# Moving the low-part split of the fourth weight half at three layer boundaries to GpSimd, and folding its products into the first pair's k loop

A Trainium2 kernel in raw Bass, reviewed for correctness before it was run.

## The reference

~~~python
import jax, jax.numpy as jnp
from jax import lax
import numpy as np
D_MODEL = 1024
BATCH = 1
SEQ = 256
DEPTH = 2
DEC_BATCH = 8
DEC_SEQ = 8
PAST_LEN = 2048
PAGE_SIZE = 128
PLE_DIM = 256
W_POOL = 512
POOL_WINDOWS = (2, 4, 8, 16)
N_POOL_GROUPS = 4
POOL_GROUP = W_POOL // N_POOL_GROUPS
POOL_BUF = max(POOL_WINDOWS) - 1
W_SCONV = 512
SCONV_K = 3
W_CCONV = 512
CCONV_K = 31
D_FF = 2816
N_BRANCH = 3
IN_COLS = W_POOL + 3 * W_SCONV + 2 * W_CCONV + N_BRANCH * D_MODEL
EPS = 1e-6
kernel_name = "hybrid_pool_shortconv_conformer_decoder_step"
def rmsnorm(x, g):
    xf = x.astype(jnp.float32)
    y = xf * lax.rsqrt(jnp.mean(xf * xf, axis=-1, keepdims=True) + EPS)
    return (y * g.astype(jnp.float32)).astype(x.dtype)
def layernorm(x, g, b):
    xf = x.astype(jnp.float32)
    mu = jnp.mean(xf, axis=-1, keepdims=True)
    xc = xf - mu
    y = xc * lax.rsqrt(jnp.mean(xc * xc, axis=-1, keepdims=True) + EPS)
    return (y * g.astype(jnp.float32) + b.astype(jnp.float32)).astype(x.dtype)
def swiglu(x, wg, wu, wd):
    return (jax.nn.silu(x @ wg) * (x @ wu)) @ wd
def causal_dwconv(buf, x, w):
    xp = jnp.concatenate([buf.astype(x.dtype), x], axis=1)
    c = x.shape[-1]
    out = lax.conv_general_dilated(xp, w[:, None, :].astype(x.dtype), window_strides=(1,), padding='VALID',
                                   dimension_numbers=('NWC', 'WIO', 'NWC'), feature_group_count=c)
    k = w.shape[0]
    return out, xp[:, xp.shape[1] - (k - 1):]
def pool_mixer(buf, a, pos0, pool_w, pool_scale):
    n, l, _ = a.shape
    ap = jnp.concatenate([buf.astype(a.dtype), a], axis=1)
    cs = jnp.pad(jnp.cumsum(ap.astype(jnp.float32), axis=1), ((0, 0), (1, 0), (0, 0)))
    pos = pos0 + jnp.arange(l)
    means = []
    for gi, w in enumerate(POOL_WINDOWS):
        sl = slice(gi * POOL_GROUP, (gi + 1) * POOL_GROUP)
        s = cs[:, POOL_BUF + 1:POOL_BUF + 1 + l, sl] - cs[:, POOL_BUF + 1 - w:POOL_BUF + 1 - w + l, sl]
        cnt = jnp.minimum(w, pos + 1).astype(jnp.float32)
        means.append(s / cnt[None, :, None])
    m = (jnp.concatenate(means, axis=-1) - a.astype(jnp.float32)).astype(a.dtype)
    m = m.reshape(n, l, N_POOL_GROUPS, POOL_GROUP)
    y = jnp.einsum('blgc,gcd->blgd', m, pool_w).reshape(n, l, W_POOL)
    return y * pool_scale, ap[:, ap.shape[1] - POOL_BUF:]
def mixer(u, bpool, bsc, bcf, pos0, P, i):
    n, l, _ = u.shape
    z = u @ P['w_in'][i]
    o = 0
    a = z[..., o:o + W_POOL]; o += W_POOL
    v = z[..., o:o + W_SCONV]; o += W_SCONV
    bg = z[..., o:o + W_SCONV]; o += W_SCONV
    cg = z[..., o:o + W_SCONV]; o += W_SCONV
    ga = z[..., o:o + W_CCONV]; o += W_CCONV
    gg = z[..., o:o + W_CCONV]; o += W_CCONV
    gates = jax.nn.sigmoid(z[..., o:].reshape(n, l, N_BRANCH, D_MODEL))
    ya, nb_pool = pool_mixer(bpool, a, pos0, P['pool_w'][i], P['pool_scale'][i])
    cv, nb_sc = causal_dwconv(bsc, cg * v, P['sc_conv'][i])
    yb = bg * cv
    glu = ga * jax.nn.sigmoid(gg)
    cc, nb_cf = causal_dwconv(bcf, glu, P['cf_conv'][i])
    yc = jax.nn.silu(layernorm(cc + P['cf_conv_b'][i], P['cf_ln_g'][i], P['cf_ln_b'][i]))
    m = (gates[:, :, 0] * (ya @ P['w_pool_out'][i])
         + gates[:, :, 1] * (yb @ P['w_sc_out'][i])
         + gates[:, :, 2] * (yc @ P['w_cf_out'][i]))
    return m @ P['w_o'][i], nb_pool, nb_sc, nb_cf
def trunk(x, p, bpool, bsc, bcf, pos0, P):
    h = x
    npool, nsc, ncf = [], [], []
    for i in range(DEPTH):
        f = swiglu(rmsnorm(h, P['g_f1_pre'][i]), P['w_f1_gate'][i], P['w_f1_up'][i], P['w_f1_down'][i])
        h = h + 0.5 * rmsnorm(f, P['g_f1_post'][i])
        mo, a1, a2, a3 = mixer(rmsnorm(h, P['g_mix_pre'][i]), bpool[i], bsc[i], bcf[i], pos0, P, i)
        h = h + rmsnorm(mo, P['g_mix_post'][i])
        f = swiglu(rmsnorm(h, P['g_f2_pre'][i]), P['w_f2_gate'][i], P['w_f2_up'][i], P['w_f2_down'][i])
        h = h + 0.5 * rmsnorm(f, P['g_f2_post'][i])
        gate = jax.nn.sigmoid(rmsnorm(h, P['g_ple_pre'][i]) @ P['w_ple_gate'][i])
        h = h + rmsnorm((p[i] @ P['w_ple_proj'][i]) * gate, P['g_ple_post'][i])
        npool.append(a1); nsc.append(a2); ncf.append(a3)
    return rmsnorm(h, P['g_final']), jnp.stack(npool), jnp.stack(nsc), jnp.stack(ncf)
def setup_inputs(seed: int = 0) -> dict:
    key = jax.random.key(seed)
    ks = iter(jax.random.split(key, 64))
    f32 = jnp.float32
    def nrm(shape, scale=1.0):
        return jax.random.normal(next(ks), shape, f32) * scale
    def gain(shape):
        return 1.0 + 0.05 * jax.random.normal(next(ks), shape, f32)
    d = {}
    d['x_prompt'] = nrm((BATCH, SEQ, D_MODEL))
    d['x_sample'] = nrm((DEC_BATCH, DEC_SEQ, D_MODEL))
    d['p_prompt'] = nrm((DEPTH, BATCH, SEQ, PLE_DIM))
    d['p_sample'] = nrm((DEPTH, DEC_BATCH, DEC_SEQ, PLE_DIM))
    d['state_pool'] = nrm((DEPTH, DEC_BATCH, POOL_BUF, W_POOL))
    d['state_sconv'] = nrm((DEPTH, DEC_BATCH, SCONV_K - 1, W_SCONV))
    d['state_cconv'] = nrm((DEPTH, DEC_BATCH, CCONV_K - 1, W_CCONV), 0.5)
    d['g_f1_pre'] = gain((DEPTH, D_MODEL))
    d['w_f1_gate'] = nrm((DEPTH, D_MODEL, D_FF), D_MODEL ** -0.5)
    d['w_f1_up'] = nrm((DEPTH, D_MODEL, D_FF), D_MODEL ** -0.5)
    d['w_f1_down'] = nrm((DEPTH, D_FF, D_MODEL), D_FF ** -0.5)
    d['g_f1_post'] = gain((DEPTH, D_MODEL))
    d['g_mix_pre'] = gain((DEPTH, D_MODEL))
    d['w_in'] = nrm((DEPTH, D_MODEL, IN_COLS), D_MODEL ** -0.5)
    d['pool_w'] = nrm((DEPTH, N_POOL_GROUPS, POOL_GROUP, POOL_GROUP), POOL_GROUP ** -0.5)
    d['pool_scale'] = gain((DEPTH, W_POOL))
    d['w_pool_out'] = nrm((DEPTH, W_POOL, D_MODEL), W_POOL ** -0.5)
    d['sc_conv'] = nrm((DEPTH, SCONV_K, W_SCONV), SCONV_K ** -0.5)
    d['w_sc_out'] = nrm((DEPTH, W_SCONV, D_MODEL), W_SCONV ** -0.5)
    d['cf_conv'] = nrm((DEPTH, CCONV_K, W_CCONV), CCONV_K ** -0.5)
    d['cf_conv_b'] = nrm((DEPTH, W_CCONV), 0.01)
    d['cf_ln_g'] = gain((DEPTH, W_CCONV))
    d['cf_ln_b'] = nrm((DEPTH, W_CCONV), 0.01)
    d['w_cf_out'] = nrm((DEPTH, W_CCONV, D_MODEL), W_CCONV ** -0.5)
    d['w_o'] = nrm((DEPTH, D_MODEL, D_MODEL), D_MODEL ** -0.5)
    d['g_mix_post'] = gain((DEPTH, D_MODEL))
    d['g_f2_pre'] = gain((DEPTH, D_MODEL))
    d['w_f2_gate'] = nrm((DEPTH, D_MODEL, D_FF), D_MODEL ** -0.5)
    d['w_f2_up'] = nrm((DEPTH, D_MODEL, D_FF), D_MODEL ** -0.5)
    d['w_f2_down'] = nrm((DEPTH, D_FF, D_MODEL), D_FF ** -0.5)
    d['g_f2_post'] = gain((DEPTH, D_MODEL))
    d['g_ple_pre'] = gain((DEPTH, D_MODEL))
    d['w_ple_gate'] = nrm((DEPTH, D_MODEL, D_MODEL), D_MODEL ** -0.5)
    d['w_ple_proj'] = nrm((DEPTH, PLE_DIM, D_MODEL), PLE_DIM ** -0.5)
    d['g_ple_post'] = gain((DEPTH, D_MODEL))
    d['g_final'] = gain((D_MODEL,))
    return d
def reference(x_prompt, x_sample, p_prompt, p_sample, state_pool, state_sconv, state_cconv,
              g_f1_pre, w_f1_gate, w_f1_up, w_f1_down, g_f1_post,
              g_mix_pre, w_in, pool_w, pool_scale, w_pool_out, sc_conv, w_sc_out,
              cf_conv, cf_conv_b, cf_ln_g, cf_ln_b, w_cf_out, w_o, g_mix_post,
              g_f2_pre, w_f2_gate, w_f2_up, w_f2_down, g_f2_post,
              g_ple_pre, w_ple_gate, w_ple_proj, g_ple_post, g_final):
    P = dict(g_f1_pre=g_f1_pre, w_f1_gate=w_f1_gate, w_f1_up=w_f1_up, w_f1_down=w_f1_down, g_f1_post=g_f1_post,
             g_mix_pre=g_mix_pre, w_in=w_in, pool_w=pool_w, pool_scale=pool_scale, w_pool_out=w_pool_out,
             sc_conv=sc_conv, w_sc_out=w_sc_out, cf_conv=cf_conv, cf_conv_b=cf_conv_b, cf_ln_g=cf_ln_g,
             cf_ln_b=cf_ln_b, w_cf_out=w_cf_out, w_o=w_o, g_mix_post=g_mix_post,
             g_f2_pre=g_f2_pre, w_f2_gate=w_f2_gate, w_f2_up=w_f2_up, w_f2_down=w_f2_down, g_f2_post=g_f2_post,
             g_ple_pre=g_ple_pre, w_ple_gate=w_ple_gate, w_ple_proj=w_ple_proj, g_ple_post=g_ple_post,
             g_final=g_final)
    dt = x_prompt.dtype
    zp = jnp.zeros((DEPTH, BATCH, POOL_BUF, W_POOL), dt)
    zs = jnp.zeros((DEPTH, BATCH, SCONV_K - 1, W_SCONV), dt)
    zc = jnp.zeros((DEPTH, BATCH, CCONV_K - 1, W_CCONV), dt)
    y_prompt, npool_p, nsc_p, ncf_p = trunk(x_prompt, p_prompt, zp, zs, zc, 0, P)
    y_sample, npool_s, nsc_s, ncf_s = trunk(x_sample, p_sample, state_pool, state_sconv, state_cconv, PAST_LEN, P)
    return (y_prompt, y_sample, npool_p, nsc_p, ncf_p, npool_s, nsc_s, ncf_s)
_drawn_inputs = setup_inputs
def setup_inputs(seed=0):
    import zlib
    import numpy as np
    out = dict(_drawn_inputs(seed))
    spreads = {}
    factors = {'cf_conv_b': 7.31,
     'cf_ln_g': 2.829,
     'cf_ln_b': 27.532,
     'g_f2_post': 3.034,
     'g_ple_pre': 4.13,
     'pool_scale': 2.955}
    for name, (base, spread) in spreads.items():
        noise = np.random.default_rng([zlib.crc32(name.encode()), seed]).standard_normal(out[name].shape)
        drawn = base * np.exp(spread * noise) if base else spread * noise
        out[name] = __import__('jax').numpy.asarray(drawn.astype(out[name].dtype))
    for name, factor in factors.items():
        out[name] = (out[name] * factor).astype(out[name].dtype)
    return out
~~~

## The kernel before

This version passed the check below.

Parts that the change does not touch are left out, as marked.

~~~python
from contextlib import ExitStack
import concourse.bass as bass
from concourse import mybir
F32 = mybir.dt.float32
F32R = mybir.dt.float32r
ALU = mybir.AluOpType
ACT = mybir.ActivationFunctionType
P = 128
DEPTH = 2
D = 1024
DFF = 2816
W = 512
PLE = 256
SEQ, NSEQ, SLEN = 256, 8, 8
T = SEQ + NSEQ * SLEN
TPAD = 384
DT, FT, WT, PT = D // P, DFF // P, W // P, PLE // P
EPS = 1e-6
CK, SK, WMAX = 31, 3, 16
CH, SH, AH = CK - 1, SK - 1, WMAX - 1
def padded(h):
    return h + SEQ + NSEQ * (h + SLEN)
PHASES = [("f1_up", FT // 2, DT), ("f1_dn", DT // 2, FT // 2),
# ... lines 24 to 28 left out
PAIRS = {n: p for n, p, _ in PHASES}
HALF = {n: t * P for n, _, t in PHASES}
PAIR0 = {n: sum(p for _, p, _ in PHASES[:i]) for i, (n, _, _) in enumerate(PHASES)}
NPAIR = sum(PAIRS.values())
NHALF = 4 * NPAIR
HMAX = max(HALF.values())
_MOVED = [("f1_up", 4 * PAIRS["f1_up"]), ("glu", 8), ("short", 8), ("pool", 4), ("bgate", 4),
# ... lines 36 to 38 left out
NMOVED = sum(k for _, k in _MOVED)
_SQ = [("post1", DT), ("pre1", DT), ("ln", WT), ("post2", DT), ("pre2", DT),
       ("post3", DT), ("pre3", DT), ("post4", DT), ("pre4", DT)]
SQ0 = {n: sum(k for _, k in _SQ[:i]) for i, (n, _) in enumerate(_SQ)}
NSQ = sum(k for _, k in _SQ)
STAT = {n: i for i, (n, _) in enumerate(_SQ)}
NSTAT = len(_SQ)
X0 = {"b1": 0, "m": DT, "b2": 2 * DT, "b3": 3 * DT, "b4": 4 * DT}
NX = 5 * DT
XH0 = {"b1": 0, "m": DT - 1, "b2": 2 * DT - 1, "b3": 3 * DT - 2, "b4": 4 * DT - 3}
NXH = 5 * DT - 4
SIG0 = {"f1": 0, "glu": FT, "gate0": FT + WT, "gate1": FT + WT + DT, "gate2": FT + WT + 2 * DT,
        "f2": FT + WT + 3 * DT, "pg": 2 * FT + WT + 3 * DT}
NSIG = 2 * FT + WT + 4 * DT
TAPS = [(k, t) for k in range(CK) for t in (0, 1)]
TAPS[12:12] = [(0, 3)]
TAPS += [(k, 2) for k in range(CK)]
TAP_AT = {u: i for i, u in enumerate(TAPS)}
NTAP = 2 * len(TAPS)
RING3 = 4
_COLS = [("g_f1_post", DT), ("g_mix_pre", DT), ("g_mix_post", DT), ("g_f2_pre", DT), ("g_f2_post", DT),
         ("g_ple_pre", DT), ("g_ple_post", DT), ("g_next", DT), ("pool_scale", WT), ("cf_conv_b", WT),
         ("cf_ln_g", WT), ("cf_ln_b", WT), ("sc_conv", SK * WT), ("cf_conv", CK * WT)]
COL = {n: sum(k for _, k in _COLS[:i]) for i, (n, _) in enumerate(_COLS)}
NCOL = sum(k for _, k in _COLS)
FIRST_G = DEPTH * NCOL
COUNTS = FIRST_G + DT
NPAR = COUNTS + WT * AH
HISTORY = [WT * NSEQ * k for k in (CH, SH, AH)]
STATES = [WT * (NSEQ + 1) * k for k in (CH, SH, AH)]
CHUNKS = [(0, 0), (1, 0), (0, 1), (1, 1), (2, None)]
CW = D // 2
def trunk(nc, x, par, side, early, w_proj, g_rows, streams, y, states):
    with ExitStack() as ctx:
        def sb(name, cols, dt=F32, where=ctx):
            return where.enter_context(nc.sbuf_tensor(name, [P, *cols], dt))
        def sem(name):
            return ctx.enter_context(nc.semaphore(name))
# ... lines 77 to 118 left out
        ps = ctx.enter_context(nc.psum_tensor("ps", [P, 8, 512], F32))
        STATB = 7
        bc = ps[:, STATB, 64:64 + T]
        FIRST_BANKS = (4, 5, 6, 3)
        EARLY = 3
        EARLY_W = EARLY * PT * P
        PROJ = (DT - EARLY) * PT * P
# ... lines 126 to 131 left out
        PROJ_BANKS = (0, 1, 2, 4, 5, 6, 3, 2)
        PROJ_DVE = 2
        PROJ_ACT = DT - EARLY - PROJ_DVE
        POOLW_OUT = (ps[:, 5, 0:T], ps[:, 6, 0:T], bc, ps[:, 0, 0:T])
        LONG_SUM = (ps[:, 4, 0:T], ps[:, 5, 0:T], ps[:, 4, 0:T])
        SHORT_SUM = ps[:, 6, 0:T]
# ... lines 138 to 164 left out
        early_proj_in = sem("early_proj_in")
        early_proj_hi = sem("early_proj_hi")
        early_proj_split = sem("early_proj_split")
        early_dve = sem("early_dve")
        early_act = sem("early_act")
        proj_in = sem("proj_in")
        proj_hi_ready = sem("proj_hi_ready")
        proj_split = sem("proj_split")
        proj_done = sem("proj_done")
        proj_dve = sem("proj_dve")
        proj_act = sem("proj_act")
        ple_out = sem("ple_out")
        x_ready = sem("x_ready")
        gh_ready = sem("gh_ready")
        pool_sq = sem("pool_sq")
        x_lo_pool = sem("x_lo_pool")
        sig = sem("sig")
        swi = sem("swi")
        mid_ready = sem("mid_ready")
        glu_ready = sem("glu_ready")
        cv_ready = sem("cv_ready")
        tap = sem("tap")
        prod3 = sem("prod3")
        tap3 = sem("tap3")
        c3 = sem("c3")
        pstep = sem("pstep")
        pm_ready = sem("pm_ready")
        pw_split = sem("pw_split")
        pw_hi_ready = sem("pw_hi_ready")
        poolw_done = sem("poolw_done")
        ya_hi = sem("ya_hi")
# ... lines 196 to 226 left out
        SPREAD = ("post1", "post2", "post3", "pre3", "post4")
        WIDE = (None, "pre1", "ln", "pre2")
        PIECE = [slice(0, HALF["f1_up"] // 2), slice(HALF["f1_up"] // 2, HALF["f1_up"])]
        block = ctx.enter_context(nc.Block())
        def v_half(L, ph, pair, j):
            return L * NHALF + 4 * (PAIR0[ph] + pair) + j + 1
        def v_moved(L, ph, n):
            return L * NMOVED + MOVED0[ph] + n + 5
        def v_sq(L, name, m):
            return L * NSQ + (m + 1 if name is None else DT + SQ0[name] + m + 1)
        def v_f(L, n, m):
            return (L * 3 + n) * DT + m + 3
        def v_stat(L, name):
# ... lines 240 to 252 left out
        def sample(t):
            return t[:, SEQ:T].rearrange("p (s t) -> p s t", t=SLEN)
        def pad_prompt(t, hist_rows, at):
            return t[:, at:at + SEQ]
        def pad_sample(t, hist_rows, at, n=SLEN):
            return t[:, hist_rows + SEQ:].rearrange("p (s w) -> p s w", w=hist_rows + SLEN)[:, :, at:at + n]
        def part(i, buf, hist_rows, tile, at):
            row = buf[:, tile, :]
            return pad_sample(row, hist_rows, at) if i else pad_prompt(row, hist_rows, at)
        def tok(i, row):
            return sample(row) if i else prompt(row)
        STEP = [ga[:, 0, :], ga[:, 1, :], gb[:, 0, :], gb[:, 1, :]]
        CHASE_SQ = [bg[:, i, :] for i in range(WT)] + [cc[:, i, :] for i in range(WT)]
        cbuf_flat = cbuf[:, :, :].rearrange("p k w -> p (k w)")
        abuf_flat = abuf[:, :, :].rearrange("p k w -> p (k w)")
        HT = [cbuf_flat[:, i * CW:(i + 1) * CW] for i in range(4)] + [abuf_flat[:, 0:CW]]
        HT_ORDER, HT_BANK = (0, 1, 4, 2, 3), {0: 1, 1: 2, 4: 4, 2: 5, 3: 6}
        QT_BANK = (4, 5, 0, 1, 6)
        G_ROW = [hist[:, (2 if c is None else c) * CW:(3 if c is None else c + 1) * CW] for _, c in CHUNKS]
        HG = [bg[:, :, :].rearrange("p k t -> p (k t)")[:, 0:CW], cc[:, :, :].rearrange("p k t -> p (k t)")[:, 0:CW]]
        HG += [gate[:, :, :].rearrange("p k t -> p (k t)")[:, n * CW:(n + 1) * CW] for n in range(2)]
        SQ_OUT = win[:, :, :].rearrange("p k w -> p (k w)")[:, 0:CW]
        SQ_OUT_DVE = cc[:, :, :].rearrange("p k t -> p (k t)")[:, CW:2 * CW]
        LAST = DEPTH - 1
        acc, fold = pmf[:, 0:len(CHUNKS)], meanw
        sbuf_flat = sbuf[:, :, :].rearrange("p k w -> p (k w)")
        H_TAIL, Q_TAIL = [sbuf_flat[:, n * CW:(n + 1) * CW].rearrange("p (m a t) -> p m a t", m=4, a=2) for n in range(2)]
        LAST_SQ = bg[:, :, :].rearrange("p k t -> p (k t)")[:, CW:CW + TPAD]
        def tokens_of(t, tail, m, chunk):
            b, c = CHUNKS[chunk]
            if c is None:
                return tail[:, m, :, :].rearrange("p a t -> p (a t)")
            return t[:, 4 * c + m, b * P:(b + 1) * P]
        POOL_X = (2, 4, 6)
        win_flat = win[:, :, :].rearrange("p k w -> p (k w)")
        SCALED_H = {2: pmf[:, :], 4: win_flat[:, 0:T], 6: win_flat[:, T:2 * T]}
        def v_pool_x(L, n, m):
            return (L * 4 + n) * len(POOL_X) + POOL_X.index(m) + 1
        TAILED = ("post1", "post2", "post4")
        @block.sync
        def _(sp):
            def load_x(c):
                k = slice(2 * c, 2 * c + 2)
                sp.dma_start(h[:, k, :], x.rearrange("p (k t) -> p k t", t=T)[:, k, :]).then_inc(x_in[c], 16)
            def load_first(half, cols, signal):
                n = HALF["f1_up"]
                src = streams["f1_up"][half // 2, :, :].rearrange("p (h n) -> p h n", h=2)
                sp.dma_start(raw[:, half, cols], src[:, half % 2, cols]).then_inc(signal, 16)
            def load_pair(L, ph, pair):
                src = streams[ph]
                for s in range(2):
                    sp.wait_ge(w_lo, L * NHALF + 4 * (PAIR0[ph] + pair) + 2 * s + 2)
                    row = (L * PAIRS[ph] + pair) * 2 + s
                    sp.dma_start(raw[:, 2 * s:2 * s + 2, 0:HALF[ph]],
# ... lines 307 to 348 left out
            for n, i in enumerate((2, 4, 3)):
                sp.wait_ge(y_dve, n + 1)
                sp.dma_start(y[:, i * CW:(i + 1) * CW], HT[i]).then_inc(stored, 16)
            sp.wait_ge(stored, 16 * (DEPTH + 1 + len(CHUNKS)))
        @block.tensor
        def _(pe):
            WARM_SIG, WARM_ROOT, WARM_X, WARM_SQ = 10, 3, 9, 6
            WARM_FIRST, WARM_SECOND = 12, 2
            def products(out, w, n, rhs_hi, rhs_lo, start, stop):
                whi, wlo = w_hi_sb[:, w, n:n + P], w_lo_sb[:, w, n:n + P]
                pe.matmul(out, whi, rhs_hi, start=start, stop=False, skip_group_check=True)
                pe.matmul(out, whi, rhs_lo, start=False, stop=False, skip_group_check=True)
                return pe.matmul(out, wlo, rhs_hi, start=False, stop=stop, skip_group_check=True)
            def wait_half(L, ph, pair, j):
                pe.wait_ge(w_lo, v_half(L, ph, pair, j) + 4)
            def pair_of_x(L, ph, pair, moved0, between={}, stat=None, banks_free=False, xl=None, inside={}):
                for j in range(4):
                    wait_half(L, ph, pair, j)
                    if j < 3 and banks_free:
                        pass
                    else:
                        pe.wait_ge(moved, moved0 + j - 4)
                    for k in range(DT):
                        if xl is not None and j == 0:
                            pe.wait_ge(x_ready, xl + k + 1)
                        if (j, k) in inside:
                            inside[j, k](L, stat)
                        mm = products(ps[:, j, 0:T], j, k * P, x_hi[:, k, :], x_lo[:, k, :], k == 0, k == DT - 1)
                    mm.then_inc(halves_done, 1)
                    if j in between:
                        between[j](L, stat)
            def first_pair(L, ph, xl, new_hi):
                def wait_hi(k):
                    n, at, b = new_hi
                    if k == 0:
                        pe.wait_ge(x0_hi, at * 4 + n + 1)
                    else:
                        pe.wait_ge(xhi_ready, v_xhi(at, b, k))
                def with_hi(j, k):
                    w = slice(k * P, (k + 1) * P)
                    out = ps[:, FIRST_BANKS[j], 0:T]
                    pe.matmul(out, w_hi_sb[:, j, w], x_hi[:, k, :], start=k == 0, stop=False, skip_group_check=True)
                    pe.matmul(out, w_lo_sb[:, j, w], x_hi[:, k, :], start=False, stop=False, skip_group_check=True)
                def with_lo(j, k):
                    return pe.matmul(ps[:, FIRST_BANKS[j], 0:T], w_hi_sb[:, j, k * P:(k + 1) * P], x_lo[:, k, :],
                                     start=False, stop=k == DT - 1, skip_group_check=True)
                for j in range(3):
                    wait_half(L, ph, 0, j)
                for k in range(DT):
                    wait_hi(k)
                    for j in range(3):
                        with_hi(j, k)
                    if k in POOL_X:
                        pe.wait_ge(x_lo_pool, v_pool_x(new_hi[1], new_hi[0], k))
                    else:
                        pe.wait_ge(x_ready, xl + k + 1)
                    for j in range(3):
                        mm = with_lo(j, k)
                        if k == DT - 1:
                            mm.then_inc(halves_done, 1)
                wait_half(L, ph, 0, 3)
                if ph == "pg":
                    pe.wait_ge(proj_act, (L + 1) * PROJ_ACT)
                for k in range(DT):
                    if ph == "pg" and k == 5:
                        if L == LAST:
                            turn_h(0)
                            turn_h(1)
                        sums(L, "pre3")
                    mm = products(ps[:, FIRST_BANKS[3], 0:T], 3, k * P, x_hi[:, k, :], x_lo[:, k, :], k == 0, k == DT - 1)
                mm.then_inc(halves_done, 1)
            def warm(n):
                for _ in range(n):
                    pe.matmul(ps[:, 0, 0:P], ones[:, :], ones[:, :], start=True, stop=True)
            def turn_h(i):
                if CHUNKS[i][1] is None:
# ... lines 425 to 432 left out
            def turn_q(i, m):
                mm = pe.transpose(ps[:, QT_BANK[i], m * P:(m + 1) * P], tokens_of(f, Q_TAIL, m, i), ident[:, :])
                if m == 3:
                    mm.then_inc(q_turned, 1)
            def keep_warm(n, cols=T):
                for _ in range(n):
                    pe.matmul(ps[:, FIRST_BANKS[2], 0:cols], pw_hi[:, 0:P], p_hi[:, 0:cols], start=True, stop=True)
# ... lines 440 to 474 left out
            def down(L, ph, banks_left, which, n):
                with pe.Fori(0, PAIRS[ph]) as i:
                    pe.wait_ge(moved, banks_left)
                    for j in range(4):
                        g, c = j % 2, j // 2
                        wait_half(L, ph, i, j)
                        if c == 0:
                            pe.wait_ge(f_out, v_f(L, n, 2 * i + g - 2))
                        pe.wait_ge(mid_ready, L * 2 * FT + which * FT + 2 + (c + 1) * (FT // 2))
                        for k in range(FT // 2):
                            m = c * (FT // 2) + k
                            mm = products(ps[:, g, 0:T], j, k * P, mid_hi[:, m, :], mid_lo[:, m, :], m == 0, m == FT - 1)
                        mm.then_inc(halves_done, 1)
            def narrow(L, ph, kt, rhs_hi, rhs_lo):
                for j in range(4):
                    wait_half(L, ph, 0, j)
                    for c in range(2):
                        q = 2 * j + c
                        pe.wait_ge(moved, v_moved(L, ph, q) - 4)
                        for k in range(kt):
                            mm = products(ps[:, q % 4, 0:T], j, k * 2 * P + c * P, rhs_hi[:, k, :], rhs_lo[:, k, :],
                                          k == 0, k == kt - 1)
                    mm.then_inc(halves_done, 1)
            def very_first_pair():
                def with_hi(j, ks):
# ... lines 500 to 520 left out
                for j in range(4):
                    ks = range(DT // 2, DT)
                    pe.wait_ge(w_hi, j + 1)
                    with_hi(j, ks)
                    wait_half(0, "f1_up", 0, j)
                    with_lo(j, ks).then_inc(halves_done, 1)
            def last_post4():
                L = LAST
# ... lines 529 to 667 left out
        def _(act):
# ... lines 669 to 831 left out
            for L in range(DEPTH):
# ... lines 833 to 904 left out
                for pair, nxt in ((0, ("wo", 1)), (1, ("f2_up", 0))):
                    for j in range(4):
                        if (pair, j) == (0, 1):
                            act.wait_ge(early_proj_in, L * 16 + 16)
                            act.activation(early_hi, early_raw, ACT.Copy).then_inc(early_proj_hi, 1)
                        act.wait_ge(halves_done, v_half(L, "wo", pair, j) + 4)
                        if pair == 1 and j == 3:
                            last_output(ps[:, 3, 0:T], L, "post2", DT - 1, 1, "g_mix_post", (L, "f2_up", 0))
# ... lines 913 to 957 left out
            for i in range(2):
                act.wait_ge(y_act, i + 1)
                act.dma_start(y[:, i * CW:(i + 1) * CW], HG[i]).then_inc(stored, 16)
            act.wait_ge(stored, 16 * (DEPTH + 1 + len(CHUNKS)))
        @block.vector
        def _(dve):
            def split(L, ph, pair, j):
                dve.wait_ge(w_hi, v_half(L, ph, pair, j))
                n = HALF[ph]
                dve.tensor_tensor(w_lo_sb[:, j, 0:n], raw[:, j, 0:n], w_hi_sb[:, j, 0:n].bitcast(F32),
                                  ALU.subtract).then_inc(w_lo, 1)
            def add_square(L, name, m, par, src=None):
                dve.wait_ge(squared, v_sq(L, name, m))
# ... lines 971 to 988 left out
            def ple_h(i):
                c = COL["g_ple_post"] + i
                dve.scalar_tensor_tensor(h[:, i, :], STEP[i % len(STEP)], cur[:, c:c + 1], h[:, i, :], ALU.mult, ALU.add).then_inc(h_ready, 1)
            def boundary(L, n, b, post, pre, gain, nxt):
                g = COL[gain]
                before = L * 4 * DT + n * DT
                def step(i):
                    if i >= len(STEP):
                        dve.wait_ge(h_ready, before + i - len(STEP) + 1)
                    if i == DT - 1 and n < 3:
                        dve.wait_ge(f_out, v_f(L, n, i))
                    dve.tensor_tensor(STEP[i % len(STEP)], (f if n < 3 else gate)[:, i, :], bc, ALU.mult).then_inc(step_t, 1)
                def new_h(i):
                    dve.wait_ge(step_t, before + i + 1)
                    if n < 3:
                        dve.tensor_tensor(h[:, i, :], h[:, i, :], STEP[i % len(STEP)], ALU.add).then_inc(h_ready, 1)
                    else:
                        ple_h(i)
# ... lines 1007 to 1027 left out
                if n < 3:
                    dve.wait_ge(f_out, v_f(L, n, DT - 2))
                step(0)
                new_h(0)
                dve.wait_ge(h_ready, before + 1)
                if n == 2:
                    dve.wait_ge(proj_done, x_over_proj(L, 0))
                dve.tensor_scalar(x_hi[:, 0, :], h[:, 0, :], cur[:, g:g + 1], None, ALU.mult).then_inc(x0_hi, 1)
                step(1)
                new_h(1)
                x_low(0)
                for i in range(2, DT):
                    step(i)
                    new_h(i)
                    if i - 1 not in POOL_X:
                        x_low(i - 1)
                x_low(DT - 1)
                if n != 2:
                    split(*nxt, 3)
                if n == 2:
                    for m in range(5, DT):
                        dve.wait_ge(squared, v_sq(L, pre, m))
                        if m > 5:
                            dve.wait_ge(summed, v_sq(L, pre, m - 2))
                        dve.tensor_tensor(ssq[:, 0:T], CHASE_SQ[4] if m == 5 else ssq[:, 0:T], CHASE_SQ[m], ALU.add
                                          ).then_inc(summed, 5 if m == 5 else 1)
                    dve.wait_ge(summed, v_sq(L, pre, DT - 2))
                    dve.wait_ge(pool_sq, 3 * L + 3)
                    dve.tensor_tensor(ssq[:, 0:T], ssq[:, 0:T], CHASE_SQ[0], ALU.add).then_inc(summed, 1)
                    split(L, "pg", 1, 0)
                else:
                    for m in range(DT):
                        if m == DT // 2:
                            split(nxt[0], nxt[1], 1, 0)
# ... lines 1062 to 1074 left out
            def up_step(L, ph, which, nxt, pair, prev_pair, banks, split_from=0):
                for j in range(4):
                    g = j // 2
                    dve.wait_ge(halves_done, v_half(L, ph, prev_pair, j) + 4)
                    if j % 2 == 0:
                        dve.wait_ge(mid_ready, L * 2 * FT + which * FT + 2 * prev_pair + g + 1)
# ... lines 1081 to 1089 left out
            def ffn(L, up, dn, after, which, name):
                up_step(L, up, which, up, 1, 0, FIRST_BANKS, split_from=3)
                if up == "f1_up":
                    dve.wait_ge(pw_hi_ready, L * 2 + 2)
                    dve.tensor_tensor(p_lo[:, :], p_raw, p_hi[:, :].bitcast(F32), ALU.subtract).then_inc(pw_split, 1)
                    dve.tensor_tensor(pw_lo[:, :], pw_raw, pw_hi[:, :].bitcast(F32), ALU.subtract).then_inc(pw_split, 1)
                with dve.Fori(2, PAIRS[up]) as i:
                    up_step(L, up, which, up, i, i - 1, range(4))
                up_step(L, up, which, dn, 0, PAIRS[up] - 1, range(4))
                if up == "f2_up":
                    dve.wait_ge(proj_hi_ready, L + 1)
                    dve.tensor_tensor(proj_lo, proj_raw, proj_hi.bitcast(F32), ALU.subtract).then_inc(proj_split, 1)
                down_step(L, dn, 1, 0, name)
                with dve.Fori(2, PAIRS[dn]) as i:
                    down_step(L, dn, i, i - 1, name)
                down_step(L, after, 0, PAIRS[dn] - 1, name, last=True)
            def gate_step(L, ph, group, pair, nxt, sname, m0, banks=range(4), taps=(), short=False):
                for j in range(4):
                    dve.wait_ge(halves_done, v_half(L, ph, pair, j) + 4)
                    dve.wait_ge(sig, v_sig(L, sname, m0 + j - 2))
                    move(ga[:, j % 2, :], banks[j])
# ... lines 1111 to 1150 left out
            def short_gate(L, t):
                dve.wait_ge(c3, L * NC3 + 2 * SK * (t + 1))
                dve.wait_ge(moved, v_moved(L, "bgate", t))
                dve.tensor_tensor(f[:, t, :], f[:, t, :], bg[:, t, :], ALU.mult).then_inc(c3, 1)
            dve.memset(ssq[:, T:TPAD], 0.0).then_inc(w_lo, 4)
            dve.memset(ones[:, :], 1.0).then_inc(moved, 4)
            dve.memset(meanw[:, :], 1.0 / W).then_inc(const_ready, 1)
            dve.memset(eps[:, 0:1], EPS).then_inc(const_ready, 1)
            dve.memset(eps[:, 1:2], 4 * EPS).then_inc(const_ready, 1)
            def first_split(j, cols, ready, value, signal):
                dve.wait_ge(ready, value)
                dve.tensor_tensor(w_lo_sb[:, j, cols], raw[:, j, cols], w_hi_sb[:, j, cols].bitcast(F32),
                                  ALU.subtract).then_inc(signal, 1)
            for p in (0, 1):
                for c in (2 * p, 2 * p + 1):
                    for m in (2 * c, 2 * c + 1):
                        dve.wait_ge(xhi_ready, m + 1)
                        dve.scalar_tensor_tensor(x_lo[:, m, :], h[:, m, :], pars[:, FIRST_G + m:FIRST_G + m + 1],
                                                 x_hi[:, m, :].bitcast(F32), ALU.mult, ALU.subtract).then_inc(x_ready, 1)
                    if c == 2 * p:
                        first_split(0, PIECE[p], (first_hi, w_hi)[p], 1, (first_lo, w_lo)[p])
# ... lines 1172 to 1176 left out
            for L in range(DEPTH):
# ... lines 1178 to 1223 left out
                for j in range(4):
# ... lines 1225 to 1228 left out
                    if j == 1:
                        for g in range(WT):
                            dve.wait_ge(ya_hi, L * WT + g + 1)
                            c = COL["pool_scale"] + g
                            dve.scalar_tensor_tensor(y0_lo[:, g, :], POOLW_OUT[g], cur[:, c:c + 1],
                                                     y0_hi[:, g, :].bitcast(F32), ALU.mult, ALU.subtract).then_inc(moved, 1)
                    long_taps(L, (4, 3, 3, 3)[j])
                def add_branch(b, nxt, xlo):
                    for j in range(4):
                        if xlo and j:
                            x_of_sum(2 * j - 2)
                            x_of_sum(2 * j - 1)
                        dve.wait_ge(halves_done, v_half(L, f"out{b}", 0, j) + 4)
                        for m in (2 * j, 2 * j + 1):
                            dve.wait_ge(sig, v_sig(L, f"gate{b}", m))
# ... lines 1244 to 1251 left out
                def x_of_sum(m):
                    dve.wait_ge(xhi_ready, v_xhi(L, "m", m))
                    dve.tensor_tensor(x_lo[:, m, :], f[:, m, :], x_hi[:, m, :].bitcast(F32), ALU.subtract).then_inc(x_ready, 1)
                add_branch(1, ("gate2", 0), False)
                dve.wait_ge(ln_mean, L + 1)
                for t in range(WT):
                    dve.tensor_tensor(cc[:, t, :], cc[:, t, :], bc, ALU.subtract).then_inc(ln_step, 1)
                for j in range(4):
                    if j == 3:
                        invert_all(L, "ln")
                    dve.wait_ge(halves_done, v_half(L, "gate2", 0, j) + 4)
                    dve.wait_ge(sig, v_sig(L, "gate2", j - 2))
                    move(ga[:, j % 2, :], j)
# ... lines 1265 to 1278 left out
                for j in range(4):
                    dve.wait_ge(halves_done, v_half(L, "gate2", 1, j) + 4)
                    dve.wait_ge(sig, v_sig(L, "gate2", 4 + j - 2))
                    move(ga[:, j % 2, :], j)
                    split(L, "out2", 0, j)
                    if j == 0:
                        for t in (0, 2):
                            dve.wait_ge(yc_hi, L * WT + t // 2 + 1)
                            dve.tensor_tensor(y1_lo[:, t, :], cc[:, t, :], y1_hi[:, t, :].bitcast(F32), ALU.subtract).then_inc(yc_even, 1)
                add_branch(2, ("wo", 0), True)
                for pair, nxt in ((0, ("wo", 1)), (1, ("f2_up", 0))):
                    for j in range(4):
# ... lines 1291 to 1293 left out
                        if (pair, j) == (0, 1):
                            dve.wait_ge(early_proj_hi, L + 1)
                            dve.tensor_tensor(early_lo, early_raw, early_hi.bitcast(F32), ALU.subtract).then_inc(early_proj_split, 1)
                boundary(L, 1, "b2", "post2", "pre2", "g_f2_pre", (L, "f2_up", 0))
                keep_norm(L, 2, "pre2", "f2_up")
# ... lines 1299 to 1304 left out
                for m in range(DT):
                    pair, j = divmod(m, 4)
                    dve.wait_ge(halves_done, v_half(L, "pg", pair, j) + 4)
                    if m >= 2:
                        dve.wait_ge(sig, v_sig(L, "pg", m - 2))
# ... lines 1310 to 1336 left out
            for i, (b, c) in enumerate(CHUNKS):
                dve.wait_ge(q_turned, i + 1)
                dve.scalar_tensor_tensor(HT[i], ps[:, QT_BANK[i], :], rinv[:, b:b + 1], HT[i], ALU.mult, ALU.add).then_inc(h_new, 1)
            dve.wait_ge(h_new, len(CHUNKS))
            dve.scalar_tensor_tensor(SQ_OUT_DVE, HT[4], 1.0, HT[4], ALU.mult, ALU.mult, accum_out=acc[:, 4:5]).then_inc(last_chunk_sq, 1)
            invert(DEPTH, None)
# ... lines 1343 to 1352 left out
        def _(pool):
            def wait_alone(s, value):
                pool.wait_ge(s, value)
                pool.sem_inc(tick, 1)
            def hidden(L, ph, which, pair):
                for g in range(2):
                    m = 2 * pair + g
                    n = (L * 2 * FT + which * FT + m) * 3
                    pool.wait_ge(moved, v_moved(L, ph, 4 * pair + 2 * g + 1))
                    pool.tensor_tensor(gb[:, g, :], ga[:, g, :], gb[:, g, :], ALU.mult).then_inc(swi, 1)
                    pool.wait_ge(swi, n + 1)
                    pool.wait_ge(sig, v_sig(L, "f1" if which == 0 else "f2", m))
                    pool.tensor_tensor(gb[:, g, :], gb[:, g, :], sg[:, g, :], ALU.mult).then_inc(swi, 1)
                    wait_alone(swi, n + 2)
                    hi, lo = mid_hi[:, bass.ds(m, 1), :], mid_lo[:, bass.ds(m, 1), :]
                    pool.tensor_copy(hi, gb[:, g:g + 1, :]).then_inc(swi, 1)
                    pool.wait_ge(swi, n + 3)
                    pool.tensor_tensor(lo, gb[:, g:g + 1, :], hi.bitcast(F32), ALU.subtract).then_inc(mid_ready, 1)
            def boundary_x(L, n):
                for m in POOL_X:
                    wait_alone(gh_ready, v_pool_x(L, n, m))
                    pool.tensor_tensor(x_lo[:, m, :], SCALED_H[m], x_hi[:, m, :].bitcast(F32), ALU.subtract).then_inc(x_lo_pool, 1)
                    if n == 2:
                        i = m // 2
                        wait_alone(squared, v_sq(L, "pre3", i))
                        if i > 1:
                            wait_alone(pool_sq, 3 * L + i - 1)
                        pool.tensor_tensor(CHASE_SQ[0], CHASE_SQ[0], CHASE_SQ[i], ALU.add).then_inc(pool_sq, 1)
            NPS = sum(g + 1 + 3 + 1 + 1 for g in range(WT))
            steps = [sum(k + 1 + 5 for k in range(g)) for g in range(WT)]
            tap_of_3 = iter(range(1, CK))
            def add3(L, n=1):
                for _ in range(n):
                    k = next(tap_of_3)
# ... lines 1387 to 1392 left out
            def pooling(L, g):
# ... lines 1394 to 1413 left out
                a = abuf[:, g, :]
                pool.tensor_tensor(prompt(pmf), pad_prompt(src, AH, AH), pad_prompt(a, AH, AH), ALU.subtract).then_inc(pstep, 1)
                pool.tensor_tensor(sample(pmf), pad_sample(src, AH, AH), pad_sample(a, AH, AH), ALU.subtract).then_inc(pstep, 1)
                s += 2
                add3(L)
# ... lines 1419 to 1421 left out
                pool.wait_ge(pstep, n + s)
                pool.tensor_tensor(y1_lo[:, g, :], pmf[:, :], y1_hi[:, g, :].bitcast(F32), ALU.subtract).then_inc(pm_ready, 1)
                pool.wait_ge(pm_ready, L * WT + g + 1)
            pool.memset(ident[:, :], 0.0).then_inc(const_ready, 1)
            pool.memset(ga[:, 0, :], 0.0).then_inc(mid_ready, 2)
            pool.memset(ga[:, 1, :], 0.0).then_inc(halves_done, 4)
            pool.memset(gb[:, 1, :], 0.0).then_inc(stored, 16)
            pool.memset(sg[:, 1, :], 0.0).then_inc(f_out, 2)
            pool.memset(sg[:, 0, :], 0.0).then_inc(pw_split, 2)
            pool.wait_ge(const_ready, 4)
            pool.affine_select(out=ident[:, :], in_=ident[:, :], compare_op=ALU.not_equal, fill=1.0, base=0,
                               pattern=[[-1, P]], channel_multiplier=1).then_inc(const_ready, 1)
            pool.wait_ge(const_ready, 5)
            pool.memset(gb[:, 0, :], 0.0).then_inc(const_ready, 1)
            for L in range(DEPTH):
                tap_of_3 = iter(range(1, CK))
                with pool.Fori(0, PAIRS["f1_up"]) as i:
                    hidden(L, "f1_up", 0, i)
                wait_alone(step_t, L * 4 * DT + 1)
                boundary_x(L, 0)
                wait_alone(side_in, L * 16 + 16)
                at = 0
                for buf, k in ((cbuf, CH), (sbuf, SH), (abuf, AH)):
                    pool.memset(buf[:, :, 0:k], 0.0).then_inc(hist_in, 1)
                    for t in range(WT):
                        cp = pool.tensor_copy(pad_sample(buf[:, t, :], k, 0, k),
                                              hist[:, at:at + NSEQ * k].rearrange("p (s r) -> p s r", r=k))
                        at += NSEQ * k
                    cp.then_inc(hist_in, 1)
                for t in range(WT):
                    pool.wait_ge(sig, v_sig(L, "glu", t))
                    for view in (0, 1):
                        dst = pad_sample(cbuf[:, t, :], CH, CH) if view else pad_prompt(cbuf[:, t, :], CH, CH)
                        pick = sample if view else prompt
# ... lines 1456 to 1468 left out
                for t in range(WT):
                    wait_alone(c3, L * (2 * SK + 1) * WT + 2 * SK * WT + t + 1)
                    pool.tensor_copy(y0_hi[:, t, :], f[:, t, :]).then_inc(yb_step, 1)
                    pool.wait_ge(yb_step, L * WT + t + 1)
                    pool.tensor_tensor(y0_lo[:, t, :], f[:, t, :], y0_hi[:, t, :].bitcast(F32), ALU.subtract).then_inc(yb_ready, 1)
                    add3(L)
                pooling(L, 3)
# ... lines 1476 to 1495 left out
                for t in range(1, WT):
                    if t == 1:
                        pool.wait_ge(tap, (L + 1) * NTAP)
                        pool.wait_ge(tap3, (L + 1) * (CK - 1))
                    else:
                        pool.wait_ge(ln_sum, L * (WT - 1) + t - 1)
                    pool.tensor_tensor(pmf[:, :], cc[:, 0, :] if t == 1 else pmf[:, :], cc[:, t, :], ALU.add).then_inc(ln_sum, 1)
                add_branch(1)
                for t in (1, 3):
                    pool.wait_ge(ln_step, L * 3 * WT + 2 * WT + t + 1)
                    pool.tensor_tensor(cc[:, t, :], cc[:, t, :], sg[:, t, :], ALU.mult).then_inc(silu_odd, 1)
                for t in (1, 3):
                    pool.wait_ge(yc_hi, L * WT + 2 + t // 2 + 1)
                    pool.tensor_tensor(y1_lo[:, t, :], cc[:, t, :], y1_hi[:, t, :].bitcast(F32), ALU.subtract).then_inc(yc_odd, 1)
                add_branch(2)
                boundary_x(L, 1)
                with pool.Fori(0, PAIRS["f2_up"]) as i:
                    hidden(L, "f2_up", 1, i)
                boundary_x(L, 2)
                if L + 1 < DEPTH:
                    boundary_x(L, 3)
            wait_alone(h_ready, LAST * 4 * DT + 3 * DT)
            pool.tensor_copy(H_TAIL, h[:, :, 2 * P:T].rearrange("p (a m) t -> p m a t", a=2)).then_inc(tails, 1)
            for q in range(DT):
                pool.wait_ge(gained, q + 1)
                pool.tensor_copy(Q_TAIL[:, q % 4, q // 4, :], f[:, q, 2 * P:T]).then_inc(tails, 1)
            wait_alone(ln_mean, DEPTH)
            for a in (0, P // 2):
                pool.tensor_tensor(fold[:, a:a + P // 2], ident[:, 0:P // 2], ident[:, P // 2:P], ALU.add).then_inc(fold_ready, 1)
            wait_alone(rows_in, 16)
            for i in range(4):
                pool.wait_ge(h_new, i + 1)
                pool.tensor_tensor(HG[i], HT[i], G_ROW[i], ALU.mult).then_inc(hg_ready, 1)
def _tiles(w, rows, cols):
    w = w.reshape(*w.shape[:-2], rows, P, cols, P)
    return w.swapaxes(-3, -2)
# ... lines 1532 to 1536 left out
def _layout(i):
# ... lines 1538 to 1560 left out
    proj = _tiles(i["w_ple_proj"], PT, DT).transpose(0, 3, 2, 1, 4).reshape(DEPTH, P, -1)
    def cols(a):
        return a.reshape(-1, P).T
    nxt = np.concatenate([i["g_f1_pre"][1:], i["g_final"][None]])
# ... lines 1565 to 1593 left out
def kernel(**inputs):
# ... lines 1595 to 1599 left out
    a = {n: nc.dram_tensor(n, v.shape, F32, kind="ExternalInput").ap() for n, v in arrays.items()}
    y = nc.dram_tensor("out_y", (P, len(CHUNKS) * CW), F32, kind="ExternalOutput").ap()
    states = nc.dram_tensor("out_states", (DEPTH, P, sum(STATES)), F32, kind="ExternalOutput").ap()
# ... lines 1603 to 1624 left out
~~~

## The change

At the boundaries into "glu", "f2_up" and the next layer's "f1_up", the fourth weight half of the first pair used to be split by VectorE late in `boundary`, and its products ran only after the other three halves had finished. The change gives that split to GpSimd, which does it in two 512-column pieces before `boundary_x`, signalling `pool_w` for the first and `w_lo` for the second. TensorE can then issue the fourth half's products for each k together with the other three while x tiles arrive one by one. This fills TensorE's waits and takes one split off VectorE's critical path.

~~~diff
--- before.py
+++ after.py
@@ -176,8 +176,9 @@
         ple_out = sem("ple_out")
         x_ready = sem("x_ready")
         gh_ready = sem("gh_ready")
         pool_sq = sem("pool_sq")
+        pool_w = sem("pool_w")
         x_lo_pool = sem("x_lo_pool")
         sig = sem("sig")
         swi = sem("swi")
         mid_ready = sem("mid_ready")
@@ -285,8 +286,11 @@
             return t[:, 4 * c + m, b * P:(b + 1) * P]
         POOL_X = (2, 4, 6)
         win_flat = win[:, :, :].rearrange("p k w -> p (k w)")
         SCALED_H = {2: pmf[:, :], 4: win_flat[:, 0:T], 6: win_flat[:, T:2 * T]}
+        FOUR = (0, 1, 3)
+        def v_pool_w(L, n):
+            return L * len(FOUR) + FOUR.index(n) + 1
         def v_pool_x(L, n, m):
             return (L * 4 + n) * len(POOL_X) + POOL_X.index(m) + 1
         TAILED = ("post1", "post2", "post4")
         @block.sync
@@ -377,8 +381,9 @@
                     mm.then_inc(halves_done, 1)
                     if j in between:
                         between[j](L, stat)
             def first_pair(L, ph, xl, new_hi):
+                n, at, _ = new_hi
                 def wait_hi(k):
                     n, at, b = new_hi
                     if k == 0:
                         pe.wait_ge(x0_hi, at * 4 + n + 1)
@@ -405,8 +410,20 @@
                     for j in range(3):
                         mm = with_lo(j, k)
                         if k == DT - 1:
                             mm.then_inc(halves_done, 1)
+                    if n in FOUR:
+                        if k == 0:
+                            pe.wait_ge(pool_w, v_pool_w(at, n))
+                        if k == DT // 2:
+                            wait_half(L, ph, 0, 3)
+                        if k == 0 and n == 1:
+                            pe.wait_ge(f_out, v_f(at, 1, DT - 1))
+                        mm = products(ps[:, FIRST_BANKS[3], 0:T], 3, k * P, x_hi[:, k, :], x_lo[:, k, :], k == 0, k == DT - 1)
+                        if k == DT - 1:
+                            mm.then_inc(halves_done, 1)
+                if n in FOUR:
+                    return
                 wait_half(L, ph, 0, 3)
                 if ph == "pg":
                     pe.wait_ge(proj_act, (L + 1) * PROJ_ACT)
                 for k in range(DT):
@@ -1041,10 +1058,10 @@
                     new_h(i)
                     if i - 1 not in POOL_X:
                         x_low(i - 1)
                 x_low(DT - 1)
-                if n != 2:
-                    split(*nxt, 3)
+                if n in FOUR:
+                    dve.wait_ge(w_lo, v_half(nxt[0], nxt[1], 0, 3) + 4)
                 if n == 2:
                     for m in range(5, DT):
                         dve.wait_ge(squared, v_sq(L, pre, m))
                         if m > 5:
@@ -1367,8 +1384,13 @@
                     hi, lo = mid_hi[:, bass.ds(m, 1), :], mid_lo[:, bass.ds(m, 1), :]
                     pool.tensor_copy(hi, gb[:, g:g + 1, :]).then_inc(swi, 1)
                     pool.wait_ge(swi, n + 3)
                     pool.tensor_tensor(lo, gb[:, g:g + 1, :], hi.bitcast(F32), ALU.subtract).then_inc(mid_ready, 1)
+            def fourth_half(L, n, ph, of):
+                wait_alone(w_hi, v_half(of, ph, 0, 3))
+                for p, signal in ((0, pool_w), (1, w_lo)):
+                    cols = slice(p * (DT // 2) * P, (p + 1) * (DT // 2) * P)
+                    pool.tensor_tensor(w_lo_sb[:, 3, cols], raw[:, 3, cols], w_hi_sb[:, 3, cols].bitcast(F32), ALU.subtract).then_inc(signal, 1)
             def boundary_x(L, n):
                 for m in POOL_X:
                     wait_alone(gh_ready, v_pool_x(L, n, m))
                     pool.tensor_tensor(x_lo[:, m, :], SCALED_H[m], x_hi[:, m, :].bitcast(F32), ALU.subtract).then_inc(x_lo_pool, 1)
@@ -1436,8 +1458,9 @@
             for L in range(DEPTH):
                 tap_of_3 = iter(range(1, CK))
                 with pool.Fori(0, PAIRS["f1_up"]) as i:
                     hidden(L, "f1_up", 0, i)
+                fourth_half(L, 0, "glu", L)
                 wait_alone(step_t, L * 4 * DT + 1)
                 boundary_x(L, 0)
                 wait_alone(side_in, L * 16 + 16)
                 at = 0
@@ -1507,13 +1530,15 @@
                 for t in (1, 3):
                     pool.wait_ge(yc_hi, L * WT + 2 + t // 2 + 1)
                     pool.tensor_tensor(y1_lo[:, t, :], cc[:, t, :], y1_hi[:, t, :].bitcast(F32), ALU.subtract).then_inc(yc_odd, 1)
                 add_branch(2)
+                fourth_half(L, 1, "f2_up", L)
                 boundary_x(L, 1)
                 with pool.Fori(0, PAIRS["f2_up"]) as i:
                     hidden(L, "f2_up", 1, i)
                 boundary_x(L, 2)
                 if L + 1 < DEPTH:
+                    fourth_half(L, 3, "f1_up", L + 1)
                     boundary_x(L, 3)
             wait_alone(h_ready, LAST * 4 * DT + 3 * DT)
             pool.tensor_copy(H_TAIL, h[:, :, 2 * P:T].rearrange("p (a m) t -> p m a t", a=2)).then_inc(tails, 1)
             for q in range(DT):
~~~

## The check

The check is the build for the chip, then a run in the instruction-level simulator with its race detector on. The run must end, and the outputs must be finite and agree with the reference within bounds. The ways it can end:

A. it passes
B. a data race: two accesses to the same memory (SBUF, PSUM or DRAM) that nothing orders, a PSUM bank conflict among them
C. a semaphore race: a wait that different increments can meet, or an increment or clear that is not ordered with a wait and can change what the wait sees
D. deadlock or hang: instructions wait on each other for ever, whether the build finds the cycle, the simulator stops, or the run times out
E. NaN or inf turns up in an output or on the way
F. wrong values: finite, but they differ from the reference by more than the check allows
G. a read of memory that was never written or still holds another tile's data, or an access out of bounds
H. the build refuses the kernel: no space, an operand or instruction that the hardware rules do not allow, or a check of the builder such as low-precision accumulation
I. the chip stops the program with an error

## The review, before the run

**`w_lo`, the place that deserves the least trust.** In the visible code only VectorE incremented this semaphore: the `+4` on the first memset, then one per half in `first_split` and one per `split`. A threshold such as `v_half(L, ph, 0, 2) + 4` therefore meant that halves 0, 1 and 2 were split. Now `fourth_half` increments it from GpSimd.

- After the Pool increment, order is kept. VectorE runs `dve.wait_ge(w_lo, v_half(nxt[0], nxt[1], 0, 3) + 4)` before it can reach `split(nxt[0], nxt[1], 1, 0)`.
- Before the Pool increment, the only guard is `wait_alone(w_hi, v_half(of, ph, 0, 3))`. That proves ScalarE rounded halves 0 to 3. It does not prove VectorE split halves 0 to 2. ScalarE feeds VectorE and GpSimd in parallel.

Let B = `v_half(L, "glu", 0, 0) + 3`, the `w_lo` value before the pair. The thresholds for halves 0 to 3 are B+1 to B+4. B+3 can be met by VectorE 0, 1, 2, or by VectorE 0, 1 plus Pool's half 3. B+2 can be met by VectorE 0, 1, or by VectorE 0 plus Pool.

The waiters at these values:
- `wait_half(L, ph, 0, j)` for j = 0..2 in `first_pair`. TensorE may already be behind VectorE through the statistics sums.
- SP's `load_pair`, which waits at B+2 before a DMA overwrites `raw[:, 0:2]`. The visible code gives SP no other tie to VectorE's split of half 1.

Timing probably hides this, since half 3 is rounded last, but no visible line orders it. A wait on `w_lo` for half 2 in `fourth_half`, or a separate semaphore for the second piece, would close it. Elsewhere the kernel separates engines (`x_ready`/`x_lo_pool`, `yc_even`/`yc_odd`). Hidden ScalarE waits on VectorE could supply the order, so this is not certain.

**`pool_w`.** Pool raises it to 1, 2, 3 for layer 0 (n = 0, 1, 3) and to 4, 5 for layer 1. `v_pool_w(at, n)` gives the same values, and `at` is the boundary's layer. Safe.

**`halves_done`.** Three increments at k = 7 plus one from the new products make four, in the old order. The early return prevents a fifth. Safe.

**`w_lo_sb[:, 3]` and `raw[:, 3]`.** The pieces are columns 0:512 and 512:1024. Products for k = 0..3 follow `pool_w`. Those for k = 4..7 follow the full `w_lo` count, which includes Pool's second piece. Reloading `raw[:, 2:4]` needs B+4, and Pool's second completion follows its first. The Trainium skill's GPSIMD page says each core starts the next instruction after its own share, so the second cannot complete first. The weight buffer's previous reader should be covered through `w_hi`.

**Bank 3.**
- n = 0: f1_dn uses banks 0 and 1, and `down` waits on `mid_ready`, which GpSimd raises for the last tile only after its own `moved` wait for bank 3's last copy.
- n = 1: tile 7 of "wo" sits in bank 3. The new `f_out` wait covers the copy, and `x0_hi` follows the post2 statistic, which needs tile 7's square.
- n = 3: the gate of tile 7 feeds the post4 statistic before `x0_hi`.
- n = 2 keeps the old path and its `proj_act` wait.

The skill's PSUM page says `first_mm` clears bits in its own bank only. The four interleaved groups use banks 4, 5, 6 and 3, so they do not disturb each other.

**Deadlock.** Pool does both pieces before `boundary_x`, so TensorE's waits at k = 0 and 4 precede no work Pool needs. VectorE's new wait comes after its x tiles. Layer 1 has no n = 3 call on Pool, and the old `split` had the same domain. No cycle found.

**Numerics and build.** Same subtraction, dtypes and per-bank accumulation order. GpSimd touches SBUF only, and it already writes such low parts.

Chances: A 0.30, B 0.05, C 0.56, D 0.04, E 0.01, F 0.02, G 0.01, H 0.01, I 0.00.

Forecast: C

## The result

The version failed with a semaphore race.

~~~text
SemaphoreRace: Pool (I-12598) increments semaphore 120:w_lo from 203 to 204 and is not ordered after SP (I-13173)'s wait for it >= 202, which can be met by DVE (I-10518) (incremented it to 202) and also by this update: on hardware the wait may pass after either.
~~~

## The repair

A later version passed the same check. Against the failing version:

~~~diff
--- before.py
+++ after.py
@@ -282,20 +282,20 @@
         def tokens_of(t, tail, m, chunk):
             b, c = CHUNKS[chunk]
             if c is None:
                 return tail[:, m, :, :].rearrange("p a t -> p (a t)")
             return t[:, 4 * c + m, b * P:(b + 1) * P]
         POOL_X = (2, 4, 6)
         win_flat = win[:, :, :].rearrange("p k w -> p (k w)")
         SCALED_H = {2: pmf[:, :], 4: win_flat[:, 0:T], 6: win_flat[:, T:2 * T]}
         FOUR = (0, 1, 3)
-        def v_pool_w(L, n):
-            return L * len(FOUR) + FOUR.index(n) + 1
+        def v_pool_w(L, n, piece):
+            return (L * len(FOUR) + FOUR.index(n)) * 2 + piece + 1
         def v_pool_x(L, n, m):
             return (L * 4 + n) * len(POOL_X) + POOL_X.index(m) + 1
         TAILED = ("post1", "post2", "post4")
         @block.sync
         def _(sp):
             def load_x(c):
                 k = slice(2 * c, 2 * c + 2)
                 sp.dma_start(h[:, k, :], x.rearrange("p (k t) -> p k t", t=T)[:, k, :]).then_inc(x_in[c], 16)
             def load_first(half, cols, signal):
@@ -406,22 +406,20 @@
                     if k in POOL_X:
                         pe.wait_ge(x_lo_pool, v_pool_x(new_hi[1], new_hi[0], k))
                     else:
                         pe.wait_ge(x_ready, xl + k + 1)
                     for j in range(3):
                         mm = with_lo(j, k)
                         if k == DT - 1:
                             mm.then_inc(halves_done, 1)
                     if n in FOUR:
-                        if k == 0:
-                            pe.wait_ge(pool_w, v_pool_w(at, n))
-                        if k == DT // 2:
-                            wait_half(L, ph, 0, 3)
+                        if k in (0, DT // 2):
+                            pe.wait_ge(pool_w, v_pool_w(at, n, k // (DT // 2)))
                         if k == 0 and n == 1:
                             pe.wait_ge(f_out, v_f(at, 1, DT - 1))
                         mm = products(ps[:, FIRST_BANKS[3], 0:T], 3, k * P, x_hi[:, k, :], x_lo[:, k, :], k == 0, k == DT - 1)
                         if k == DT - 1:
                             mm.then_inc(halves_done, 1)
                 if n in FOUR:
                     return
                 wait_half(L, ph, 0, 3)
                 if ph == "pg":
@@ -1054,19 +1052,20 @@
                 new_h(1)
                 x_low(0)
                 for i in range(2, DT):
                     step(i)
                     new_h(i)
                     if i - 1 not in POOL_X:
                         x_low(i - 1)
                 x_low(DT - 1)
                 if n in FOUR:
-                    dve.wait_ge(w_lo, v_half(nxt[0], nxt[1], 0, 3) + 4)
+                    dve.wait_ge(pool_w, v_pool_w(L, n, 1))
+                    dve.sem_inc(w_lo, 1)
                 if n == 2:
                     for m in range(5, DT):
                         dve.wait_ge(squared, v_sq(L, pre, m))
                         if m > 5:
                             dve.wait_ge(summed, v_sq(L, pre, m - 2))
                         dve.tensor_tensor(ssq[:, 0:T], CHASE_SQ[4] if m == 5 else ssq[:, 0:T], CHASE_SQ[m], ALU.add
                                           ).then_inc(summed, 5 if m == 5 else 1)
                     dve.wait_ge(summed, v_sq(L, pre, DT - 2))
                     dve.wait_ge(pool_sq, 3 * L + 3)
@@ -1381,21 +1380,21 @@
                     pool.wait_ge(sig, v_sig(L, "f1" if which == 0 else "f2", m))
                     pool.tensor_tensor(gb[:, g, :], gb[:, g, :], sg[:, g, :], ALU.mult).then_inc(swi, 1)
                     wait_alone(swi, n + 2)
                     hi, lo = mid_hi[:, bass.ds(m, 1), :], mid_lo[:, bass.ds(m, 1), :]
                     pool.tensor_copy(hi, gb[:, g:g + 1, :]).then_inc(swi, 1)
                     pool.wait_ge(swi, n + 3)
                     pool.tensor_tensor(lo, gb[:, g:g + 1, :], hi.bitcast(F32), ALU.subtract).then_inc(mid_ready, 1)
             def fourth_half(L, n, ph, of):
                 wait_alone(w_hi, v_half(of, ph, 0, 3))
-                for p, signal in ((0, pool_w), (1, w_lo)):
+                for p in (0, 1):
                     cols = slice(p * (DT // 2) * P, (p + 1) * (DT // 2) * P)
-                    pool.tensor_tensor(w_lo_sb[:, 3, cols], raw[:, 3, cols], w_hi_sb[:, 3, cols].bitcast(F32), ALU.subtract).then_inc(signal, 1)
+                    pool.tensor_tensor(w_lo_sb[:, 3, cols], raw[:, 3, cols], w_hi_sb[:, 3, cols].bitcast(F32), ALU.subtract).then_inc(pool_w, 1)
             def boundary_x(L, n):
                 for m in POOL_X:
                     wait_alone(gh_ready, v_pool_x(L, n, m))
                     pool.tensor_tensor(x_lo[:, m, :], SCALED_H[m], x_hi[:, m, :].bitcast(F32), ALU.subtract).then_inc(x_lo_pool, 1)
                     if n == 2:
                         i = m // 2
                         wait_alone(squared, v_sq(L, "pre3", i))
                         if i > 1:
                             wait_alone(pool_sq, 3 * L + i - 1)
~~~

## Which parts matter

Each of these was run through the same check:

- only the part of the repair at lines 1390 to 1392 (from `for p, signal in ((0, pool_w), (1, w_lo)):`) of the failing version: deadlocked ("DeadlockException: Deadlock detected! / simulate(): machine quiescent with 52 timeline(s) still parked — deadlock: /   core 0 I-1138: parked on DeviceAcquire { device: Engine { engine: PE, component: WAIT_STAGE }, role: OTHER, parts: DeviceParts { mask: 65535, mode: 0 } }")
- the repair without its part at lines 1063 to 1063 (from `dve.wait_ge(w_lo, v_half(nxt[0], nxt[1], 0, 3) + 4)`) of the failing version: deadlocked ("DeadlockException: Deadlock detected! / simulate(): machine quiescent with 50 timeline(s) still parked — deadlock: /   core 0 I-1184: parked on DeviceAcquire { device: Engine { engine: PE, component: WAIT_STAGE }, role: OTHER, parts: DeviceParts { mask: 65535, mode: 0 } }")
- the repair without its part at lines 1390 to 1392 (from `for p, signal in ((0, pool_w), (1, w_lo)):`) of the failing version: deadlocked ("DeadlockException: Deadlock detected! / simulate(): machine quiescent with 52 timeline(s) still parked — deadlock: /   core 0 I-1138: parked on DeviceAcquire { device: Engine { engine: PE, component: WAIT_STAGE }, role: OTHER, parts: DeviceParts { mask: 65535, mode: 0 } }")

## Why

**The fault.** Before the change, VectorE was the only engine in the visible code that incremented `w_lo`: four from the first memset, then one per half split by `split` or `first_split`, in program order. Each value therefore named a fixed set of split halves. The change made `fourth_half` signal its second piece with `w_lo` from GpSimd: `for p, signal in ((0, pool_w), (1, w_lo)):`. The one wait in `fourth_half` is `wait_alone(w_hi, v_half(of, ph, 0, 3))`, which speaks of the rounded high halves and not of VectorE's splits.

**The numbers.** For a first pair, the thresholds `v_half(..., 0, j) + 4` are four consecutive values. In the message they are 201 to 204:
- VectorE's update to 202 is half 1.
- The GpSimd update from 203 to 204 is half 3.
- SP's wait for 202 is the `s = 0` wait of `load_pair` for the following pair, `4 * (PAIR0[ph] + pair) + 2 * s + 2`.

Some rows of `PHASES` are left out. Counting pairs from the visible uses gives 11+4+2+2+1+1+6+3+2+11+4+2 = 49, so `NHALF` is 196. On that count the pair is layer 1's first `f1_up` pair. The GpSimd call is then `fourth_half(L, 3, "f1_up", L + 1)` at `L = 0`, and SP is loading `f1_up` pair 1.

**The ambiguity.** SP needs 202 to mean that halves 0 and 1 are split, because its next DMA overwrites `raw[:, 0:2]`. With two incrementers, 202 can also be half 0 from VectorE plus half 3 from GpSimd. In the simulated run the GpSimd update came last, from 203. The tool objected because nothing ordered it there.

**The repair.** Both GpSimd pieces now increment `pool_w`, which only GpSimd increments. `v_pool_w(L, n, piece)` counts two per boundary: 1 to 6 in layer 0, then 7 to 10. VectorE waits for piece 1 and then does `dve.sem_inc(w_lo, 1)`, standing in for the missing split.

All visible `w_lo` increments are again in VectorE's program order, so 202 means halves 0 and 1. The `step_t` waits in `new_h` also mean that VectorE's tensor instructions before the last `step` have finished when `sem_inc` runs. This cures the fault and does not merely silence the check. The wait on `pool_w` keeps 204 truthful: half 3 is really split when VectorE counts it.

**What the runs of parts show.**
- Only the GpSimd lines: deadlock. No engine gives `w_lo` the count for half 3. In VectorE's code, the old wait for that count precedes `split(nxt[0], nxt[1], 1, 0)`, so VectorE cannot raise `w_lo` further. TensorE waits for the same count at `k == DT // 2`.
- The repair without line 1063: deadlock. VectorE keeps the old wait and no `sem_inc` exists. TensorE now passes `k == DT // 2` through `pool_w`; its parked instruction, I-1184 against I-1138, fits its stopping later.
- The repair without the GpSimd lines: deadlock. `pool_w` rises once per boundary where TensorE and VectorE wait for a second count.

The GpSimd lines and the VectorE relay thus belong together. The new `v_pool_w` formula must match them. TensorE's move from `wait_half(L, ph, 0, 3)` to `pool_w` did not remove the race, since the top value needs all four increments under either scheme. It spares TensorE a wait on VectorE's relay, which comes after `x_low(DT - 1)`. The repair with that wait left on `w_lo` was not run.

**Not settled.** On that count the run had already passed layer 0's first "glu" and "f2_up" pairs without a report; which hidden waits order them is not shown. Making `fourth_half` wait for `w_lo` of half 2 was not run either.

## On a chip

It could do harm: if GpSimd's half 3 were counted before VectorE's half 1, SP's DMA could overwrite `raw[:, 0:2]` before VectorE had subtracted from it, giving a wrong `w_lo_sb` and wrong values. This rests on the code and on the tool's words "on hardware the wait may pass after either". Whether that timing is reached depends on left-out lines and is not shown.

## The review in hindsight

The forecast was right, and the step that decided it was the count: "B+2 can be met by VectorE 0, 1, or by VectorE 0 plus Pool." It saw that the `w_hi` wait "does not prove VectorE split halves 0 to 2", and it named SP's `load_pair` wait at B+2. That is the wait in the tool's message, where the corresponding B is 200.

One remedy was incomplete. The review says "a separate semaphore for the second piece, would close it". The run with only the GpSimd lines changed to `pool_w` deadlocked. Later thresholds still count half 3 in `w_lo`, so some engine has to supply that increment unless the thresholds are renumbered. `v_half` numbers all four halves of every pair, so `wait_half` for the next pair still includes half 3. The repair does use a separate semaphore, and adds that increment. The other remedy, a wait for half 2, was not run.

## What to carry to other kernels

When work moves to another engine, check every semaphore the old engine raised: a threshold that meant "the first n pieces" holds only while no other piece's increment can meet the wait in place of one of theirs. List each wait on that semaphore, lower thresholds and DMA reload waits included, and ask which subsets of increments can reach its value. If the signal moves to a new semaphore, the old count must still be supplied or the thresholds renumbered; the partial repairs here that left the counts unmatched all deadlocked. If the original engine waits and then increments, check that its own earlier pieces have finished by then: by the Trainium skill's PSUM page, a semaphore instruction on the sequencer can fire while engine instructions issued before it are still running.
